# A change to a kernel

A Trainium2 kernel in raw Bass. Each change is traced through the code before it is run; then its result is given, and at the end why.

## The inputs

From the reference program:

~~~python
D_MODEL = 1024
BATCH = 1
SEQ = 1024
DEPTH = 1
N_BRANCH = 4
BW = 256
EPS = 1e-6
RWKV_HEADS = 4
RWKV_HEAD = BW // RWKV_HEADS
RWKV_DECAY_LORA = 64
RWKV_A_LORA = 64
RWKV_SHIFT_WIDTH = 3 * BW + RWKV_DECAY_LORA + RWKV_A_LORA
RWKV_LN_EPS = 64e-5
HGRN_HEADS = 4
HGRN_EXPAND = BW // HGRN_HEADS
HGRN_VHEAD = BW // HGRN_HEADS
HGRN_CHUNK = 64
RET_HEADS = 4
RET_VHEAD = BW // RET_HEADS
RET_QKHEAD = RET_VHEAD // 2
RET_QK = RET_HEADS * RET_QKHEAD
RET_CHUNK = 128
ROPE_BASE = 10000.0
LRU_BLOCKS = 4
LRU_BLOCK = BW // LRU_BLOCKS
CONV_WIDTH = 4
LRU_C = 8.0
IN_SPLITS = (
    BW, BW, BW, RWKV_DECAY_LORA, RWKV_A_LORA, BW,
    BW, BW, BW, BW,
    RET_QK, RET_QK, BW, BW,
    BW, BW,
    N_BRANCH * D_MODEL,
)
IN_WIDTH = sum(IN_SPLITS)
kernel_name = "hybrid_rwkv7_hgrn2_retnet_rglru_trunk"
~~~

The reference program's inputs, by name, type and shape:

~~~text
x: float32 [1, 1024, 1024]
c: float32 [1, 1024]
norm_g: float32 [1, 1024]
w_mod: float32 [1, 1024, 3072]
b_mod: float32 [1, 3072]
w_in: float32 [1, 1024, 7552]
rwkv_mu: float32 [1, 896]
rwkv_w0: float32 [1, 256]
rwkv_w2: float32 [1, 64, 256]
rwkv_a0: float32 [1, 256]
rwkv_a2: float32 [1, 64, 256]
rwkv_kk: float32 [1, 256]
rwkv_ka: float32 [1, 256]
rwkv_rk: float32 [1, 256]
rwkv_ln_g: float32 [1, 256]
rwkv_ln_b: float32 [1, 256]
hgrn_lb: float32 [1, 256]
hgrn_norm_g: float32 [1, 256]
ret_norm_g: float32 [1, 256]
lru_conv_w: float32 [1, 4, 256]
lru_conv_b: float32 [1, 256]
lru_wa: float32 [1, 4, 64, 64]
lru_ba: float32 [1, 256]
lru_wx: float32 [1, 4, 64, 64]
lru_bx: float32 [1, 256]
lru_lam: float32 [1, 256]
w_branch: float32 [1, 4, 256, 1024]
w_out: float32 [1, 1024, 1024]
final_g: float32 [1024]
~~~

## The kernel

This version passes the check below. Parts that the changes do not touch are left out, as marked.

~~~python
from contextlib import ExitStack
import numpy as np
import concourse.bass as bass
from concourse import mybir
F32 = mybir.dt.float32
F32R = mybir.dt.float32r
ACT = mybir.ActivationFunctionType
ALU = mybir.AluOpType
P = 128
T = 1024
D = 1024
BW = 256
KT = D // P
HALF = 512
NT = T // P
C = 64
RET_SCALE = 32 ** -0.5
EPS = 1e-6
RWKV_LN_EPS = 64e-5
LEVELS = (64, 32, 16, 8, 4, 2, 1)
NLOW = 6
AR, AK, AV, AWA, AG = 0, 2, 4, 6, 7
BQ, BF, BI, BG = 9, 11, 13, 15
CQ, CK, CV, CG = 17, 18, 19, 21
DX, DG = 23, 25
MG = 27
PARAMS = (("c", 8), ("norm_g", 8), ("b_mod", 16), ("mu", 7), ("w0", 2), ("a0", 2), ("kk", 2), ("ka", 2),
          ("rk", 2), ("ln_g", 2), ("ln_b", 2), ("lb", 2), ("hgrn_g", 2), ("ret_g", 2), ("conv_w", 8),
          ("conv_b", 2), ("ba", 2), ("bx", 2), ("lam", 2), ("eps", 1), ("ln_eps", 1), ("gamma_c", 1))
TABLES = (("ident", 128), ("blockones", 128), ("perm", 128), ("xi", 128), ("zeta", 128), ("decay", 512),
          ("low", NLOW * 32), ("m_rwkv", 128), ("lev", 6 * 64), ("up1", 64), ("eye64", 64), ("ret_head", 4))
def columns(fields):
    at, n = {}, 0
    for name, k in fields:
        at[name] = (n, n + k)
        n += k
    return at, n
PCOL, NPAR = columns(PARAMS)
TCOL, NTAB = columns(TABLES)
PROJ = {DX: 0, DX + 1: 1, DG: 2, DG + 1: 3, AR: 8, AR + 1: 9, AK: 10, AK + 1: 11, AV: 12, AV + 1: 13, AWA: 16,
        CQ: 20, CK: 21, CG: 6, CG + 1: 7, CV: 6, CV + 1: 7, BI: 10, BI + 1: 11, BQ: 0, BQ + 1: 1, AG: 2, AG + 1: 3, BG: 10, BG + 1: 11}
TIME_MAJOR = {CV: (22, 0), CV + 1: (22, 1), BI: (8, 0), BI + 1: (8, 1)}
GATED = (DG, DG + 1, CG, CG + 1, AG, AG + 1, BG, BG + 1)
BULK_D = [DX, DX + 1, DG, DG + 1]
BULK_A = [AR, AR + 1, AK, AK + 1, AV, AV + 1, AWA]
BULK_C = [CQ, CK, CV, CV + 1, CG, CG + 1]
BULK_B = [BF, BF + 1, AG, AG + 1, BI, BI + 1, BQ, BQ + 1, BG, BG + 1]
MERGE_BRANCHES = (3, 2, 0, 1)
MERGE_TILES = [(b, m) for b in MERGE_BRANCHES for m in (4, 5, 6, 7, 2, 3, 0, 1)]
BULK = (BULK_D + BULK_A + BULK_C + [MG + 8 * b + m for b, m in MERGE_TILES[:16]] + BULK_B
        + [MG + 8 * b + m for b, m in MERGE_TILES[16:]])
BULK_AT = {ct: n for n, ct in enumerate(BULK)}
Y_SLOT = {3: 2, 2: 6, 0: 2, 1: 10}
MERGED = 16
def build(nc, ins, out_d):
    x_d, w_mod_d, w_in_d, w_branch_d, w_out_d = (ins[n] for n in ("x", "w_mod", "w_in", "w_branch", "w_out"))
    with ExitStack() as ctx:
        def sb(name, shape, dt=F32):
            return ctx.enter_context(nc.sbuf_tensor(name, shape, dt))
        def sem(name):
            return ctx.enter_context(nc.semaphore(name))
        counts = {}
        def after(s):
            counts[s.name] = counts.get(s.name, 0) + 1
            return counts[s.name]
# ... lines 66 to 102 left out
        s_squares = sem("squares")
# ... lines 104 to 108 left out
        s_kz_tm_ready = sem("kz_tm_ready")
        s_ret_r_ready = sem("ret_r_ready")
        s_ret_q_ready = sem("ret_q_ready")
        s_ret_p_ready = sem("ret_p_ready")
# ... lines 113 to 142 left out
        s_b_z_ready = sem("b_z_ready")
        s_b_o_ready = sem("b_o_ready")
        s_b_s_ready = sem("b_s_ready")
        s_b_p_ready = sem("b_p_ready")
        s_b_scores_done = sem("b_scores_done")
        s_b_o_done = sem("b_o_done")
# ... lines 149 to 185 left out
        s_b_k_sig = sem("b_k_sig")
        s_b_gate_landed = sem("b_gate_landed")
        s_xr_landed = [sem(f"xr_landed{i}") for i in range(4)]
        s_final_g_landed = sem("final_g_landed")
# ... lines 190 to 195 left out
        s_vector_step = sem("vector_step")
# ... lines 197 to 208 left out
        slots = sb("slots", [P, 24, T])
# ... lines 210 to 216 left out
        bank = [ctx.enter_context(nc.psum_tensor(f"bank{i}", [P, HALF], F32)) for i in range(8)]
        def slot(i):
            return slots[:, i, :]
        def pair(i):
            return slots[:, i:i + 2, :]
        def pc(name, j=0):
            a = PCOL[name][0] + j
            return par[:, a:a + 1]
        def pcs(name):
            a, b = PCOL[name]
            return par[:, a:b]
        def tb(name):
            a, b = TCOL[name]
            return tab[:, a:b]
        def st(a, n):
            return stage[:, a:a + n]
# ... lines 233 to 260 left out
        def m13(h):
            return m_all[:, h % 2, 0, h // 2, :]
        def m24(h):
            return m_all[:, h % 2, 1, h // 2, :]
        xx = st(3844, 512).rearrange("p (a h t) -> p a h t", a=2, h=4)
        G = st(4356, 128)
# ... lines 267 to 280 left out
        OUT_W = (12, 13, 14, 15, 8, 9, 0, 1)
        def over(name, at, dt=F32):
            return nc.alloc_sbuf_tensor_at(name, [P, T], dt, offset=at)[:, :]
# ... lines 284 to 297 left out
        def _(sp):
            sp.dma_start(par[:, :], ins["params"]).then_inc(s_params_landed, 16)
            for i in range(NT // 2):
                sp.dma_start(slot(MERGED + i), x_d[0, i * P:(i + 1) * P, :]).then_inc(s_x_landed[i], 16)
# ... lines 302 to 306 left out
            for i in range(NT // 2, NT):
                sp.dma_start(slot(MERGED + i), x_d[0, i * P:(i + 1) * P, :]).then_inc(s_x_landed[i], 16)
            merge = 0
            for bi, ct in enumerate(BULK):
                if bi == 1:
                    for src, dst in ((ins["tables"][:, P:], tab[:, P:]), (ins["wa2"], wa2[:, :]),
                                     (ins["reset64"], reset)):
                        sp.dma_start(dst, src).then_inc(s_tables_landed, 16)
                    sp.wait_ge(s_lru_w_zero, 1)
                    for g, name in enumerate(("lru_wa", "lru_wx")):
                        for q in range(4):
                            j, r = q // 2, slice(64 * (q % 2), 64 * (q % 2) + 64)
                            sp.dma_start(lru_w[r, 2 * g + j, r], ins[name][0, q, :, :]).then_inc(
                                s_lru_w_landed, 16)
                for p in range(2):
# ... lines 322 to 326 left out
                if ct >= MG:
                    b, m = MERGE_TILES[merge]
                    if merge >= 2:
                        sp.wait_ge(s_br_done, 2 * (merge - 1))
                    src = w_branch_d[0, b, :, m * P:(m + 1) * P]
                    sp.dma_start(w_branch[merge % 2][:, :, :], src.rearrange("(k p) c -> p k c", p=P)).then_inc(
                        s_w_branch_landed[merge % 2], 16)
                    merge += 1
        @block.gpsimd
        def _(pool):
            nc.gpsimd.memset(lru_w[:, :, :], 0.0).then_inc(s_lru_w_zero, 1)
            def split_out_w(k):
                pool.wait_ge(s_x_landed[k], 32)
                if k < 4:
                    pool.wait_ge(s_y_ready[1], 4)
                else:
                    pool.wait_ge(s_gate_acc, 8)
                nc.gpsimd.tensor_copy(out_w_hi[k], out_w_raw[k]).then_inc(s_pool_step, 1)
                pool.wait_ge(s_pool_step, after(s_pool_step))
                nc.gpsimd.tensor_tensor(out_w_lo[k], out_w_raw[k], out_w_hi[k].bitcast(F32), ALU.subtract).then_inc(s_out_w_ready, 1)
# ... lines 347 to 377 left out
        def _(pe):
            mm = pe.matmul
            state = {"bi": 0, "merge": 0, "piece": 0, "turned": 0, "after_merge": False}
            def project(count):
                for _ in range(count):
# ... lines 383 to 385 left out
                    if state["after_merge"]:
                        pe.wait_ge(s_merged, 2 * state["merge"])
                        pe.wait_ge(s_evac, 2 * bi)
                        state["after_merge"] = False
# ... lines 390 to 394 left out
            def turn_tile(ct):
                bi = BULK_AT[ct]
                for n in range(2):
                    pe.wait_ge(s_evac, 2 * bi + n + 1)
                    for i4 in range(4):
                        last = pe.transpose(bank[(0 if bi % 2 == 0 else 2) + n][:, i4 * P:(i4 + 1) * P],
                                            slot(PROJ[ct])[:, n * HALF + i4 * P:n * HALF + (i4 + 1) * P], ident)
                    last.then_inc(s_tm_turned, 1)
                state["turned"] += 1
# ... lines 404 to 427 left out
            def project_part(part):
                bi = state["bi"]
                if part == 0:
                    pe.wait_ge(s_evac, 2 * bi - 2)
                    if BULK[bi - 2] in TIME_MAJOR:
                        pe.wait_ge(s_tm_ready, 4)
                stream(bi, BULK[bi], (0, 1) if bi % 2 == 0 else (2, 3), (part,))
            def fill(count):
                for _ in range(count):
                    merge_piece(state["piece"] % 10)
                    state["piece"] += 1
            def merge_piece(piece):
                bi, mi = state["bi"], state["merge"]
                if piece < 8:
                    if piece == 0:
# ... lines 443 to 456 left out
                if n == 1:
                    state["merge"] += 1
                    state["after_merge"] = True
            pe.wait_ge(s_ident_landed, 16)
# ... lines 461 to 509 left out
            def head_sums(src, turn):
                for j in range(2):
                    pe.wait_ge(s_squares, 2 * turn + j + 1)
                    for n in range(2):
                        mm(bank[4 + 2 * j + n][:, :], blockones,
                           slot(src + j)[:, n * HALF:(n + 1) * HALF], start=True, stop=True).then_inc(s_head_sums, 1)
# ... lines 516 to 534 left out
            v_c = pair(22).rearrange("p a t -> p (a t)").rearrange("p (i c) -> p i c", i=NT)
            pe.wait_ge(s_kz_tm_ready, 2)
            pe.wait_ge(s_ret_r_ready, 1)
            def ret_scores(i):
                pe.wait_ge(s_ret_q_ready, i + 1)
                if i >= 2:
                    pe.wait_ge(s_ret_p_ready, i - 1)
                mm(bank[5 + i % 2][:, :], slot(21)[:, i * P:(i + 1) * P], ret_q[i % 2], start=True, stop=True).then_inc(s_ret_s_done, 1)
            ret_scores(0)
            for i in range(NT):
                ts = slice(i * P, (i + 1) * P)
                if i + 1 < NT:
                    ret_scores(i + 1)
                mm(bank[4][:, 0:256], kz_tm[:, i, :], v_c[:, i, :], start=True, stop=True).then_inc(s_ret_kv_done, 1)
                project_part(i % 4)
                pe.wait_ge(s_ret_p_ready, i + 1)
                if i:
                    pe.wait_ge(s_ret_o_ready, i)
                for j in range(2):
                    mm(bank[7][:, j * P:(j + 1) * P], ret_r[:, j * P:(j + 1) * P], slot(16)[:, ts], start=True,
                       stop=False, skip_group_check=True)
                    for h in (2 * j, 2 * j + 1):
                        last = mm(bank[7][64 * (h % 2):64 * (h % 2) + 64, j * P:(j + 1) * P],
                                  v_c[:, i, 64 * h:64 * h + 64], ret_p[i % 2][:, h, :], start=False, stop=True,
                                  skip_group_check=True)
                last.then_inc(s_ret_o_done, 1)
                if i + 1 < NT:
                    pe.wait_ge(s_ret_r_ready, i + 2)
            fill(2)
            head_sums(16, 1)
            fill(2)
            pe.wait_ge(s_roots, 8)
            def turn(o, src):
                return pe.transpose(o, src, ident)
            def rwkv_products(i):
                ts = slice(i * P, (i + 1) * P)
                if i:
                    pe.wait_ge(s_a_y_ready, 2 * i)
                    pe.wait_ge(s_a_g_ready, 4 * i)
                pe.wait_ge(s_a_ends_ready, i + 1)
                turn(bank[4][:, 0:128], slot(12)[:, ts])
                turn(bank[4][:, 128:256], slot(13)[:, ts])
                for j in range(2):
                    turn(bank[4][:, 256 + j * P:384 + j * P], a_r[:, 2 * j:2 * j + 2, 0, :])
                turn(bank[5][:, 0:128], b_end[:, 0:2, :]).then_inc(s_a_tm1_done, 1)
                turn(bank[5][:, 128:256], b_end[:, 2:4, :])
# ... lines 581 to 600 left out
            def each(f):
                for h in range(4):
                    for c in range(2):
                        last = f(h, slice(64 * c, 64 * c + 64), c)
                return last
# ... lines 606 to 689 left out
            for i in range(NT):
                ts = slice(i * P, (i + 1) * P)
                pe.wait_ge(s_b_z_ready, i + 1)
                if i:
                    pe.wait_ge(s_b_o_ready, i)
                    pe.wait_ge(s_b_s_ready, 2 * i + 1)
                    pe.wait_ge(s_b_p_ready, i)
# ... lines 697 to 721 left out
                pe.wait_ge(s_b_s_ready, 2 * i + 1)
                for h in range(4):
                    j, r = h // 2, slice(64 * (h % 2), 64 * (h % 2) + 64)
                    hc = slice(64 * h, 64 * h + 64)
                    def o(a, b):
                        return bank[7][r, j * P + a:j * P + b]
                    mm(o(0, 128), h_s[r, j * 64:j * 64 + 64], h_qe[r, j, :], start=True, stop=False,
                       skip_group_check=True)
                    last = mm(o(0, 128), v_b[:, i, hc], h_p[:, h, :], start=False, stop=True, skip_group_check=True)
                last.then_inc(s_b_o_done, 1)
                pe.wait_ge(s_b_ke_ready, i + 1)
                for h in range(4):
                    j, r = h // 2, slice(64 * (h % 2), 64 * (h % 2) + 64)
                    hc = slice(64 * h, 64 * h + 64)
                    last = mm(bank[6][r, 384 + j * 64:448 + j * 64], ke_tm[:, hc], v_b[:, i, hc], start=True, stop=True)
                last.then_inc(s_b_snew_done, 1)
                fill(6 if i + 1 < NT else 3)
            pe.wait_ge(s_b_s_ready, 17)
            pe.wait_ge(s_squares, 8)
            for n in range(2):
                for j in range(2):
                    mm(bank[4 + 2 * j + n][:, :], blockones, slot(12 + j)[:, n * HALF:(n + 1) * HALF],
                       start=True, stop=True).then_inc(s_head_sums, 1)
            fill(83)
            pe.wait_ge(s_gate_acc, 8)
            pe.wait_ge(s_roots, 16)
            pe.wait_ge(s_ones2_ready, 1)
            for n in range(2):
                mm(bank[4 + n][:, :], ones2, slot(3)[:, n * HALF:(n + 1) * HALF], start=True, stop=True).then_inc(s_gate_done, 1)
            pe.wait_ge(s_out_w_ready, KT)
            pe.wait_ge(s_gate_read, 2)
            for tt in range(NT):
                for n in range(2):
                    bk = bank[(2 * tt + n) % 8]
                    if tt >= 4:
                        pe.wait_ge(s_out_read, 2 * (tt - 4) + n + 1)
                    if n == 0:
                        pe.wait_ge(s_merged_lo_ready, tt + 1)
                    for k in range(KT):
                        for q, (m, w) in enumerate(((merged_hi, out_w_hi), (merged_lo, out_w_hi),
# ... lines 762 to 767 left out
        def _(act):
            act.dma_start(ident, ins["tables"][:, 0:P]).then_inc(s_ident_landed, 16)
            def halves(n):
                return slice(n * HALF, (n + 1) * HALF)
            act.wait_ge(s_params_landed, 16)
            nc.scalar.activation(cond, pcs("c"), ACT.Silu).then_inc(s_cond_ready, 1)
            act.wait_ge(s_cond_ready, after(s_cond_ready))
            def squares_of_x(n):
                for i in range(4 * n, 4 * n + 4):
                    act.wait_ge(s_x_landed[i], 16)
                    nc.scalar.activation(scratch, slot(MERGED + i), ACT.Square, accum_out=ssq[:, i:i + 1])\
                        .then_inc(s_x_squares, 1)
                    act.wait_ge(s_x_squares, after(s_x_squares))
                half = slice(4 * n, 4 * n + 4)
                nc.scalar.activation(rs[:, half], ssq[:, half], ACT.Sqrt, scale=1.0 / D, bias=pc("eps"))\
                    .then_inc(s_x_rms, 1)
                act.wait_ge(s_x_rms, after(s_x_rms))
            def normalise_x(n):
                act.wait_ge(s_rs_ready, n + 1)
                for i in range(4 * n, 4 * n + 4):
                    nc.scalar.activation(slot(MERGED + i), slot(MERGED + i), ACT.Copy, scale=rs[:, i:i + 1])\
                        .then_inc(s_xn_ready, 1)
                    act.wait_ge(s_xn_ready, after(s_xn_ready))
# ... lines 791 to 794 left out
            for u in range(16):
                n, k = u // 8, u % 8
                act.wait_ge(s_hn_f32_ready, u + 1)
                nc.scalar.activation(hn_hi[:, k, halves(n)], hn_f32[u % 4], ACT.Copy).then_inc(s_hn_hi_ready, 1)
                act.wait_ge(s_hn_hi_ready, after(s_hn_hi_ready))
            act.wait_ge(s_lam_abs, 1)
# ... lines 801 to 804 left out
            act.wait_ge(s_lb_exp, after(s_lb_exp))
            state = {"bi": 0, "merge": 0}
            def evac(count):
                for _ in range(count):
# ... lines 809 to 811 left out
                    for n in range(2):
                        act.wait_ge(s_proj_done, 2 * bi + n + 1)
                        src = bank[banks[n]][:, :]
                        if ct in (BF, BF + 1):
                            nc.scalar.activation(b_f_raw[ct - BF][:, halves(n)], src, ACT.Copy).then_inc(s_evac, 1)
                            act.wait_ge(s_evac, after(s_evac))
                        else:
                            nc.scalar.activation(slot(PROJ[ct])[:, halves(n)], src,
                                                 ACT.Silu if ct in GATED else ACT.Copy).then_inc(s_evac, 1)
                            act.wait_ge(s_evac, after(s_evac))
                    state["bi"] += 1
            def evac_turned(ct, turned):
                bi = BULK_AT[ct]
                s0, j = TIME_MAJOR[ct]
                dst = pair(s0).rearrange("p a t -> p (a t)").rearrange("p (i c) -> p i c", i=NT)
                for n in range(2):
                    act.wait_ge(s_tm_turned, 2 * turned + n + 1)
                    nc.scalar.activation(dst[:, 4 * n:4 * n + 4, j * P:(j + 1) * P],
                                         bank[(0 if bi % 2 == 0 else 2) + n][:, :].rearrange("p (i c) -> p i c", c=P),
                                         ACT.Copy).then_inc(s_tm_ready, 1)
                    act.wait_ge(s_tm_ready, after(s_tm_ready))
            def merge_gate():
                bi, mi = state["bi"], state["merge"]
                for n in range(2):
                    act.wait_ge(s_proj_done, 2 * bi + n + 1)
                    if mi:
                        act.wait_ge(s_merged, 2 * (mi - 1) + n + 1)
                    nc.scalar.activation(sig[n], bank[n][:, :], ACT.Sigmoid).then_inc(s_evac, 1)
                    act.wait_ge(s_evac, after(s_evac))
                state["bi"] += 1
                state["merge"] += 1
            act.wait_ge(s_mod_read, 2)
            evac(4)
            for j in range(2):
                for g, bias in enumerate(("ba", "bx")):
                    for n in range(2):
                        act.wait_ge(s_gates_done, 4 * j + 2 * g + n + 1)
                        dst = slot(j) if g == 0 else slot(14 + j)
                        nc.scalar.activation(dst[:, halves(n)], bank[4 + 2 * g + n][:, :], ACT.Sigmoid,
                                             bias=pc(bias, j)).then_inc(s_gates_ready, 1)
                        act.wait_ge(s_gates_ready, after(s_gates_ready))
# ... lines 853 to 868 left out
            for j in range(2):
                for g, bias in enumerate(("w0", "a0")):
                    for n in range(2):
                        act.wait_ge(s_gates_done, 8 + 4 * j + 2 * g + n + 1)
                        dst = slot(j) if g == 0 else slot(14 + j)
                        nc.scalar.activation(dst[:, halves(n)], bank[4 + 2 * g + n][:, :], ACT.Sigmoid,
                                             bias=pc(bias, j)).then_inc(s_gates_ready, 1)
                        act.wait_ge(s_gates_ready, after(s_gates_ready))
            for j in range(2):
                act.wait_ge(s_a_kk_ready, j + 1)
                nc.scalar.activation(slot(18 + j), slot(4 + j), ACT.Square).then_inc(s_squares, 1)
                act.wait_ge(s_squares, after(s_squares))
            act.dma_start(slot(16), ins["cos"]).then_inc(s_cos_landed, 16)
            act.dma_start(slot(17), ins["sin"]).then_inc(s_sin_landed, 16)
            evac(1)
            for j in range(2):
                for n in range(2):
                    act.wait_ge(s_head_sums, 2 * j + n + 1)
                    nc.scalar.activation(slot(18 + j)[:, halves(n)], bank[4 + 2 * j + n][:, :], ACT.Sqrt)\
                        .then_inc(s_roots, 1)
                    act.wait_ge(s_roots, after(s_roots))
# ... lines 890 to 899 left out
            for i in range(NT):
# ... lines 901 to 905 left out
                if i % 4 == 3:
                    evac(1)
            def squares(src, tmp):
                for j in range(2):
                    nc.scalar.activation(slot(tmp + j), slot(src + j), ACT.Square).then_inc(s_squares, 1)
                    act.wait_ge(s_squares, after(s_squares))
            def roots(tmp, turn, scale, eps):
                for j in range(2):
                    act.wait_ge(s_head_sums, 4 * turn + 2 * j + 2)
                    for n in range(2):
                        nc.scalar.activation(slot(tmp + j)[:, halves(n)], bank[4 + 2 * j + n][:, :],
                                             ACT.Sqrt, scale=scale, bias=pc(eps)).then_inc(s_roots, 1)
                        act.wait_ge(s_roots, after(s_roots))
            def decays(i):
# ... lines 920 to 932 left out
                act.wait_ge(s_a_e_ready, after(s_a_e_ready))
            squares(18, 16)
            decays(0)
            roots(16, 1, 1.0 / 64, "eps")
            for i in range(NT):
# ... lines 938 to 942 left out
                act.wait_ge(s_a_tm_ready, after(s_a_tm_ready))
                merge_gate()
                act.wait_ge(s_a_p_done, i + 1)
                nc.scalar.activation(p_sb, bank[4][:, 0:256], ACT.Copy).then_inc(s_a_p_ready, 1)
# ... lines 947 to 961 left out
                if i + 1 < NT:
                    decays(i + 1)
                merge_gate()
            act.wait_ge(s_a_y_ready, 16)
            act.wait_ge(s_a_g_ready, 32)
# ... lines 967 to 970 left out
            act.wait_ge(s_merged, 32)
            act.dma_start(st(4352, T), ins["reset128"]).then_inc(s_reset128_landed, 16)
            for j in range(2):
                act.wait_ge(s_b_f_ready, j + 1)
# ... lines 975 to 977 left out
            act.wait_ge(s_a_centred, 4)
            squares(4, 6)
            act.wait_ge(s_a_rk_ready, 2)
            evac(1)
# ... lines 982 to 991 left out
                act.wait_ge(s_a_bonus_read, 2 * j + 2)
                nc.scalar.activation(slot(12 + j), b_f_raw[j], ACT.Sigmoid, scale=-1.0).then_inc(s_b_k_sig, 1)
                act.wait_ge(s_b_k_sig, after(s_b_k_sig))
            evac(2)
            for i in range(NT):
                act.wait_ge(s_b_scores_done, 2 * i + 1)
                nc.scalar.activation(ke_tm, bank[6][:, 0:256], ACT.Copy).then_inc(s_b_ke_ready, 1)
                act.wait_ge(s_b_ke_ready, after(s_b_ke_ready))
                act.wait_ge(s_b_o_done, i + 1)
                nc.scalar.activation(pair(6)[:, :, i * P:(i + 1) * P],
                                     bank[7][:, 0:256].rearrange("p (j t) -> p j t", j=2), ACT.Copy)\
                    .then_inc(s_b_o_ready, 1)
                act.wait_ge(s_b_o_ready, after(s_b_o_ready))
                if i + 1 < NT:
                    act.wait_ge(s_b_d_ready, i + 2)
                    nc.scalar.activation(dz[:, :, :, :], dz[:, :, :, :], ACT.Exp).then_inc(s_b_e_ready, 1)
                    act.wait_ge(s_b_e_ready, after(s_b_e_ready))
                    merge_gate()
            squares(6, 12)
            merge_gate()
            for n in range(2):
                for j in range(2):
                    act.wait_ge(s_head_sums, 12 + 2 * n + j + 1)
                    nc.scalar.activation(slot(12 + j)[:, halves(n)], bank[4 + 2 * j + n][:, :], ACT.Sqrt,
                                         scale=1.0 / 64, bias=pc("eps")).then_inc(s_roots, 1)
                    act.wait_ge(s_roots, after(s_roots))
            act.wait_ge(s_y_ready[1], 4)
            act.dma_start(slot(2), ins["b_gate"].partition_broadcast(P)).then_inc(s_b_gate_landed, 16)
            for k in range(KT):
                if k >= 4:
                    act.wait_ge(s_gate_acc, k - 3)
                    merge_gate()
                act.dma_start(gate_w[k % 4], w_mod_d[0, k * P:(k + 1) * P, 2 * D:3 * D]).then_inc(
                    s_w_mod_landed[k % 4], 16)
                act.dma_start(out_w_raw[k], w_out_d[0, k * P:(k + 1) * P, :]).then_inc(s_x_landed[k], 16)
            for _ in range(4):
                merge_gate()
            act.dma_start(xr[0], x_d[0, 0:P, :]).then_inc(s_xr_landed[0], 16)
            act.dma_start(final_g, ins["final_g"].partition_broadcast(P)).then_inc(s_final_g_landed, 16)
            def split_merged(tt):
                if tt >= 2:
                    act.wait_ge(s_out_done, 2 * (tt - 1))
                nc.scalar.activation(merged_hi[tt % 2].rearrange("p (k t) -> p k t", t=P),
                                     slots[:, MERGED:MERGED + KT, tt * P:(tt + 1) * P], ACT.Copy)\
                    .then_inc(s_merged_hi_ready, 1)
                act.wait_ge(s_merged_hi_ready, after(s_merged_hi_ready))
            act.wait_ge(s_merged, 64)
            split_merged(0)
            split_merged(1)
            for i in range(1, 4):
                act.dma_start(xr[i], x_d[0, i * P:(i + 1) * P, :]).then_inc(s_xr_landed[i], 16)
            for tt in range(NT):
                if tt + 2 < NT:
                    split_merged(tt + 2)
                act.wait_ge(s_h_ready, 2 * tt + 2)
                nc.scalar.activation(fin_squares, xr[tt % 4], ACT.Square, accum_out=ssq2[:, tt:tt + 1])\
                    .then_inc(s_h_squares, 1)
                act.wait_ge(s_h_squares, after(s_h_squares))
# ... lines 1050 to 1061 left out
        def _(dve):
            def halves(n):
                return slice(n * HALF, (n + 1) * HALF)
            MUL, ADD, SUB, MAX = ALU.mult, ALU.add, ALU.subtract, ALU.max
# ... lines 1066 to 1107 left out
            for u in range(17):
# ... lines 1109 to 1117 left out
                if u % 2 == 1:
                    v = u - 1
                    dve.wait_ge(s_hn_hi_ready, v + 1)
                    o = (slice(None), v % 8, halves(v // 8))
                    nc.vector.tensor_tensor(hn_lo[o], hn_f32[v % 4], hn_hi[o].bitcast(F32), SUB)\
                        .then_inc(s_hn_even_ready, 1)
# ... lines 1124 to 1208 left out
            for j in range(2):
                nc.vector.tensor_scalar(slot(4 + j), slot(10 + j), pc("kk", j), None, MUL).then_inc(s_a_kk_ready, 1)
                dve.wait_ge(s_a_kk_ready, after(s_a_kk_ready))
            for j in range(2):
                dve.wait_ge(s_gates_ready, 8 + 4 * (j + 1))
                a, k, ld = slot(14 + j), slot(10 + j), slot(j)
                nc.vector.tensor_scalar(slot(22 + j), a, 1.0, pc("ka", j), SUB, MUL).then_inc(s_vector_step, 1)
                dve.wait_ge(s_vector_step, after(s_vector_step))
                nc.vector.scalar_tensor_tensor(out=k, in0=slot(22 + j), scalar=1.0, in1=k, op0=ADD, op1=MUL)\
                    .then_inc(s_vector_step, 1)
                dve.wait_ge(s_vector_step, after(s_vector_step))
                nc.vector.tensor_scalar(ld, ld, float(-np.exp(-0.5)), None, MUL).then_inc(s_vector_step, 1)
                dve.wait_ge(s_vector_step, after(s_vector_step))
                dve.wait_ge(s_tables_landed, TAB_DMAS)
                nc.vector.tensor_tensor_scan(slot(22 + j), reset, ld, 0.0, MUL, ADD).then_inc(s_vector_step, 1)
                dve.wait_ge(s_vector_step, after(s_vector_step))
                nc.vector.tensor_copy(ld, slot(22 + j)).then_inc(s_a_b_ready, 1)
                dve.wait_ge(s_a_b_ready, after(s_a_b_ready))
            for j in range(2):
                dve.wait_ge(s_roots, 2 * j + 2)
                n, kk, a = slot(18 + j), slot(4 + j), slot(14 + j)
                nc.vector.tensor_scalar(n, n, 1e-12, None, MAX).then_inc(s_vector_step, 1)
                dve.wait_ge(s_vector_step, after(s_vector_step))
                nc.vector.reciprocal(n, n).then_inc(s_vector_step, 1)
                dve.wait_ge(s_vector_step, after(s_vector_step))
                nc.vector.scalar_tensor_tensor(out=kk, in0=kk, scalar=-1.0, in1=n, op0=MUL, op1=MUL)\
                    .then_inc(s_vector_step, 1)
                dve.wait_ge(s_vector_step, after(s_vector_step))
                nc.vector.scalar_tensor_tensor(out=a, in0=kk, scalar=-1.0, in1=a, op0=MUL, op1=MUL)\
                    .then_inc(s_a_norms_used, 1)
                dve.wait_ge(s_a_norms_used, after(s_a_norms_used))
            dve.wait_ge(s_cos_landed, 16)
            dve.wait_ge(s_sin_landed, 16)
            for q in range(2):
                for n in range(2):
                    dve.wait_ge(s_rot_done, 2 * q + n + 1)
                    s = slot(20 + q)[:, halves(n)]
                    nc.vector.tensor_tensor(rope_tmp[n], bank[4 + 2 * q + n][:, :], slot(17)[:, halves(n)], MUL)\
                        .then_inc(s_vector_step, 1)
                    dve.wait_ge(s_vector_step, after(s_vector_step))
                    nc.vector.tensor_tensor(s, s, slot(16)[:, halves(n)], MUL).then_inc(s_vector_step, 1)
                    dve.wait_ge(s_vector_step, after(s_vector_step))
                    nc.vector.tensor_tensor(s, s, rope_tmp[n], ADD).then_inc(s_vector_step, 1)
                    dve.wait_ge(s_vector_step, after(s_vector_step))
            def by_chunk(ap):
                return ap.rearrange("p (i t) -> p i t", t=P)
            def over_chunks(name):
                return tb(name).unsqueeze(1).to_broadcast([P, NT, P])
# ... lines 1257 to 1261 left out
            dve.wait_ge(s_vector_step, after(s_vector_step))
            nc.vector.memset(ret_r, 0.0).then_inc(s_ret_r_ready, 1)
            dve.wait_ge(s_ret_r_ready, after(s_ret_r_ready))
            heads = tb("ret_head").unsqueeze(2)
            def ret_mask_q(i):
                q_all = slot(20)[:, i * P:(i + 1) * P].unsqueeze(1).to_broadcast([P, 4, P])
                if i >= 2:
                    dve.wait_ge(s_ret_s_done, i - 1)
                nc.vector.tensor_tensor(ret_q[i % 2], q_all, heads.to_broadcast([P, 4, P]), MUL)\
                    .then_inc(s_ret_q_ready, 1)
                dve.wait_ge(s_ret_q_ready, after(s_ret_q_ready))
            ret_mask_q(0)
            ret_mask_q(1)
            for i in range(NT):
                dve.wait_ge(s_ret_kv_done, i + 1)
                nc.vector.tensor_tensor(ret_kv.rearrange("p (h v) -> p h v", h=4),
                                        bank[4][:, 0:256].rearrange("p (h v) -> p h v", h=4),
                                        heads.to_broadcast([P, 4, C]), MUL).then_inc(s_vector_step, 1)
                dve.wait_ge(s_vector_step, after(s_vector_step))
                if i >= 2:
                    dve.wait_ge(s_ret_o_done, i - 1)
                dve.wait_ge(s_ret_s_done, i + 1)
                nc.vector.tensor_tensor(ret_p[i % 2].rearrange("p h t -> p (h t)"), bank[5 + i % 2][:, :],
                                        tb("decay"), MUL).then_inc(s_ret_p_ready, 1)
                dve.wait_ge(s_ret_p_ready, after(s_ret_p_ready))
                if i + 2 < NT:
                    ret_mask_q(i + 2)
                dve.wait_ge(s_ret_o_done, i + 1)
                nc.vector.scalar_tensor_tensor(out=ret_r, in0=ret_r, scalar=pc("gamma_c"), in1=ret_kv,
                                               op0=MUL, op1=ADD).then_inc(s_ret_r_ready, 1)
                dve.wait_ge(s_ret_r_ready, after(s_ret_r_ready))
            def normed(o, tmp, turn, gain, g, final):
                for j in range(2):
                    dve.wait_ge(s_roots, 4 * turn + 2 * j + 2)
                    nc.vector.reciprocal(slot(tmp + j), slot(tmp + j)).then_inc(s_vector_step, 1)
                    dve.wait_ge(s_vector_step, after(s_vector_step))
                    nc.vector.tensor_tensor(slot(o + j), slot(o + j), slot(tmp + j), MUL).then_inc(s_vector_step, 1)
                    dve.wait_ge(s_vector_step, after(s_vector_step))
                    nc.vector.scalar_tensor_tensor(out=slot(g + j), in0=slot(o + j), scalar=pc(gain, j),
                                                   in1=slot(g + j), op0=MUL, op1=MUL).then_inc(final, 1)
                    dve.wait_ge(final, after(final))
            nc.vector.memset(Ep[:, :, 0:1], 1.0).then_inc(s_a_starts_ready, 1)
            dve.wait_ge(s_a_starts_ready, after(s_a_starts_ready))
            state = {"merge": 0}
            def merge():
                mi = state["merge"]
                b, m = MERGE_TILES[mi]
                bi = BULK_AT[MG + 8 * b + m]
                for n in range(2):
                    dve.wait_ge(s_evac, 2 * bi + n + 1)
                    dve.wait_ge(s_br_done, 2 * mi + n + 1)
                    o = slot(MERGED + m)[:, halves(n)]
                    if mi == 4 and n == 0:
                        dve.wait_ge(s_y_ready[2], 2)
                    if mi < 8:
                        nc.vector.tensor_tensor(o, sig[n], bank[2 + n][:, :], MUL).then_inc(s_merged, 1)
                        dve.wait_ge(s_merged, after(s_merged))
                    else:
                        nc.vector.tensor_tensor(sig[n], sig[n], bank[2 + n][:, :], MUL).then_inc(s_vector_step, 1)
                        dve.wait_ge(s_vector_step, after(s_vector_step))
                        nc.vector.tensor_tensor(o, o, sig[n], ADD).then_inc(s_merged, 1)
                        dve.wait_ge(s_merged, after(s_merged))
                state["merge"] += 1
            nc.vector.memset(G, 0.0).then_inc(s_a_g_zero, 1)
            dve.wait_ge(s_a_g_zero, after(s_a_g_zero))
            def prep(i):
                tsl = slice(i * P, (i + 1) * P)
                def four(s):
                    return pair(s)[:, :, tsl].rearrange("p j (c t) -> p j c t", t=C)
                def jc(ap):
                    return ap.rearrange("p (j c) t -> p j c t", c=2)
# ... lines 1333 to 1351 left out
            for i in range(NT):
# ... lines 1353 to 1359 left out
                def heads_of(a, par):
                    return xx[:, a, :, :].rearrange("p (j o) t -> p j o t", o=2)[:, :, par, :]
# ... lines 1362 to 1369 left out
                def lev(l):
                    return tb("lev")[:, l * C:(l + 1) * C].unsqueeze(1).to_broadcast([P, 4, C])
# ... lines 1372 to 1380 left out
                for l in range(1, 6):
# ... lines 1382 to 1391 left out
                    if i == 0 and l < 5:
                        j, n = (l - 1) // 2, (l - 1) % 2
                        dve.wait_ge(s_roots, 4 + l)
                        q = slot(16 + j)[:, halves(n)]
                        nc.vector.reciprocal(q, q).then_inc(s_ret_norm_ready, 1)
                        dve.wait_ge(s_ret_norm_ready, after(s_ret_norm_ready))
                merge()
                for c in range(2):
                    n = 2 * i + c
# ... lines 1401 to 1423 left out
                if i + 1 < NT:
                    prep(i + 1)
                merge()
            for j in range(2):
                dve.wait_ge(s_b_f_sig, j + 1)
# ... lines 1429 to 1433 left out
            for j in range(2):
                for n in range(2):
                    dve.wait_ge(s_a_mean_done, 2 * j + n + 1)
                    y = slot(4 + j)[:, halves(n)]
                    nc.vector.scalar_tensor_tensor(out=y, in0=bank[4 + 2 * j + n][:, :], scalar=-1.0 / 64,
                                                   in1=y, op0=MUL, op1=ADD).then_inc(s_a_centred, 1)
# ... lines 1440 to 1467 left out
            for j in range(2):
# ... lines 1469 to 1476 left out
                for n in range(2):
                    dve.wait_ge(s_a_bonus_done, 2 * j + n + 1)
                    nc.vector.tensor_tensor(q[:, halves(n)], slot(12 + j)[:, halves(n)],
                                            bank[4 + 2 * j + n][:, :], MUL).then_inc(s_a_bonus_read, 1)
                    dve.wait_ge(s_a_bonus_read, after(s_a_bonus_read))
# ... lines 1482 to 1495 left out
            def decayed(i):
                tsl = slice(i * P, (i + 1) * P)
                dve.wait_ge(s_b_e_ready, i + 1)
                q, k = pair(0)[:, :, tsl], pair(12)[:, :, tsl]
                for li, hl in enumerate(LEVELS):
                    zz = dz[:, li, :, :].rearrange("p j (n s) -> p j n s", s=2 * hl)
                    kk = k.rearrange("p j (n s) -> p j n s", s=2 * hl)
                    qq = q.rearrange("p j (n s) -> p j n s", s=2 * hl)
                    nc.vector.tensor_tensor(zz[:, :, :, 0:hl], zz[:, :, :, 0:hl], kk[:, :, :, 0:hl], MUL)\
                        .then_inc(s_vector_step, 1)
                    dve.wait_ge(s_vector_step, after(s_vector_step))
                    nc.vector.tensor_tensor(zz[:, :, :, hl:2 * hl], zz[:, :, :, hl:2 * hl],
                                            qq[:, :, :, hl:2 * hl], MUL).then_inc(s_vector_step, 1)
                    dve.wait_ge(s_vector_step, after(s_vector_step))
                nc.vector.tensor_copy(e_last, dz[:, 7, :, P - 1:P].rearrange("p j t -> p (j t)"))\
                    .then_inc(s_vector_step, 1)
                dve.wait_ge(s_vector_step, after(s_vector_step))
                nc.vector.tensor_tensor(h_qe, dz[:, 7, :, :], q, MUL).then_inc(s_vector_step, 1)
                dve.wait_ge(s_vector_step, after(s_vector_step))
                nc.vector.tensor_tensor(dz[:, 8, :, :], dz[:, 8, :, :], k, MUL).then_inc(s_b_z_ready, 1)
                dve.wait_ge(s_b_z_ready, after(s_b_z_ready))
            decayed(0)
            for i in range(NT):
# ... lines 1519 to 1541 left out
                        dve.wait_ge(s_vector_step, after(s_vector_step))
                for nb in range(4):
                    r = slice(32 * nb, 32 * nb + 32)
                    nc.vector.tensor_copy(h_p[r, :, 32 * nb:32 * nb + 32], h_diag[r, :, :])\
                        .then_inc(s_vector_step if nb < 3 else s_b_p_ready, 1)
                    dve.wait_ge(s_vector_step if nb < 3 else s_b_p_ready, after(s_vector_step if nb < 3 else s_b_p_ready))
                if i + 1 < NT:
                    exponents(i + 1)
                dve.wait_ge(s_b_snew_done, i + 1)
                for j in range(2):
                    nc.vector.scalar_tensor_tensor(out=h_s[:, j * 64:(j + 1) * 64],
                                                   in0=h_s[:, j * 64:(j + 1) * 64],
                                                   scalar=e_last[:, j:j + 1],
                                                   in1=bank[6][:, 384 + j * 64:448 + j * 64], op0=MUL,
                                                   op1=ADD).then_inc(s_b_s_ready, 1)
                    dve.wait_ge(s_b_s_ready, after(s_b_s_ready))
                if i + 1 < NT:
                    decayed(i + 1)
                merge()
            for j in range(2):
                nc.vector.scalar_tensor_tensor(out=slot(10 + j), in0=slot(6 + j), scalar=pc("hgrn_g", j),
                                               in1=slot(10 + j), op0=MUL, op1=MUL).then_inc(s_vector_step, 1)
                dve.wait_ge(s_vector_step, after(s_vector_step))
            for n in range(2):
                for j in range(2):
                    dve.wait_ge(s_roots, 12 + 2 * n + j + 1)
                    q, y = slot(12 + j)[:, halves(n)], slot(10 + j)[:, halves(n)]
                    nc.vector.reciprocal(q, q).then_inc(s_vector_step, 1)
                    dve.wait_ge(s_vector_step, after(s_vector_step))
                    nc.vector.tensor_tensor(y, y, q, MUL).then_inc(s_y_ready[1], 1)
                    dve.wait_ge(s_y_ready[1], after(s_y_ready[1]))
            nc.vector.memset(ones2, 1.0).then_inc(s_ones2_ready, 1)
            dve.wait_ge(s_ones2_ready, after(s_ones2_ready))
            for k in range(KT):
                if k >= 4:
                    merge()
                dve.wait_ge(s_w_mod_landed[k % 4], 32 + 16 * (k // 4 + 1))
                if k == 0:
                    nc.vector.tensor_scalar(slot(3), gate_w[0], cond[:, 0:1], None, MUL).then_inc(s_gate_acc, 1)
                    dve.wait_ge(s_gate_acc, after(s_gate_acc))
                else:
                    nc.vector.scalar_tensor_tensor(out=slot(3), in0=gate_w[k % 4],
                                                   scalar=cond[:, k:k + 1], in1=slot(3), op0=MUL, op1=ADD)\
                        .then_inc(s_gate_acc, 1)
                    dve.wait_ge(s_gate_acc, after(s_gate_acc))
            for _ in range(4):
                merge()
            dve.wait_ge(s_b_gate_landed, 16)
            for n in range(2):
                dve.wait_ge(s_gate_done, n + 1)
                nc.vector.tensor_tensor(slot(2)[:, halves(n)], slot(2)[:, halves(n)], bank[4 + n][:, :], ADD)\
                    .then_inc(s_gate_read, 1)
                dve.wait_ge(s_gate_read, after(s_gate_read))
            def split_merged(tt):
                dve.wait_ge(s_merged_hi_ready, tt + 1)
                tt_hi = merged_hi[tt % 2].rearrange("p (k t) -> p k t", t=P)
                nc.vector.tensor_tensor(merged_lo[tt % 2].rearrange("p (k t) -> p k t", t=P),
                                        slots[:, MERGED:MERGED + KT, tt * P:(tt + 1) * P],
                                        tt_hi.bitcast(F32), SUB).then_inc(s_merged_lo_ready, 1)
                dve.wait_ge(s_merged_lo_ready, after(s_merged_lo_ready))
# ... lines 1602 to 1604 left out
            for i in range(NT):
                dve.wait_ge(s_xr_landed[i % 4], 16 * (i // 4 + 1))
                for n in range(2):
                    dve.wait_ge(s_out_done, 2 * i + n + 1)
                    tmp = fin_tmp[:, halves(n)]
                    nc.vector.tensor_tensor(tmp, bank[(2 * i + n) % 8][:, :], slot(2)[:, halves(n)], MUL)\
                        .then_inc(s_out_read, 1)
                    dve.wait_ge(s_out_read, after(s_out_read))
                    nc.vector.tensor_tensor(xr[i % 4][:, halves(n)], xr[i % 4][:, halves(n)], tmp, ADD)\
                        .then_inc(s_h_ready, 1)
                    dve.wait_ge(s_h_ready, after(s_h_ready))
# ... lines 1616 to 1623 left out
TAB_DMAS = 48
# ... lines 1625 to 1661 left out
def kernel(**inputs):
# ... lines 1663 to 1666 left out
    def cols(v):
        return v.reshape(-1, P).T
    fields = {
        "c": cols(a["c"]), "norm_g": cols(a["norm_g"]), "b_mod": cols(a["b_mod"][0, :2 * D]), "mu": cols(a["rwkv_mu"]),
        "w0": cols(a["rwkv_w0"]), "a0": cols(a["rwkv_a0"]), "kk": cols(a["rwkv_kk"]), "ka": cols(a["rwkv_ka"]),
        "rk": cols(a["rwkv_rk"]), "ln_g": cols(a["rwkv_ln_g"]), "ln_b": cols(a["rwkv_ln_b"]), "lb": cols(a["hgrn_lb"]),
        "hgrn_g": cols(a["hgrn_norm_g"]), "ret_g": cols(a["ret_norm_g"]), "conv_w": cols(a["lru_conv_w"]),
# ... lines 1674 to 1677 left out
    arrays = {
        "x": a["x"], "w_mod": a["w_mod"], "w_in": a["w_in"], "w_branch": a["w_branch"], "w_out": a["w_out"],
        "params": np.concatenate([fields[n] for n, _ in PARAMS], 1), "wa2": np.concatenate([a["rwkv_w2"][0], a["rwkv_a2"][0]], 0),
        "lru_wa": a["lru_wa"], "lru_wx": a["lru_wx"], "b_gate": a["b_mod"][0, 2 * D:], "final_g": a["final_g"],
        "tables": consts["tables"], "cos": consts["cos"], "sin": consts["sin"],
        "reset64": consts["reset64"], "reset128": consts["reset128"],
# ... lines 1684 to 1686 left out
    ins = {n[3:]: nc.dram_tensor(n, v.shape, F32, kind="ExternalInput").ap() for n, v in arrays.items()}
    out = nc.dram_tensor("out", (1, T, D), F32, kind="ExternalOutput").ap()
    build(nc, ins, out)
    r = _run(nc, [arrays], core_ids=[0])
    return r.results[0]["out"]
~~~

## The check

Each version is built for the chip and then run in the instruction-level simulator with its race detector on. The run must end, and the outputs must be finite and agree with the reference within bounds. A version can fail by a data race, a semaphore race, a deadlock, NaN or inf, wrong values, a read of memory that it has not written, or a refusal by the build. The simulator fills memory that was never written with NaN and refuses most reads of bytes that still belong to an earlier tile.

## Change 1, to the kernel above

~~~diff
--- before.py
+++ after.py
@@ -550,6 +550,7 @@
                 pe.wait_ge(s_ret_p_ready, i + 1)
                 if i:
                     pe.wait_ge(s_ret_o_ready, i)
+                    pe.wait_ge(s_ret_r_ready, i + 1)
                 for j in range(2):
                     mm(bank[7][:, j * P:(j + 1) * P], ret_r[:, j * P:(j + 1) * P], slot(16)[:, ts], start=True,
                        stop=False, skip_group_check=True)
@@ -558,8 +559,6 @@
                                   v_c[:, i, 64 * h:64 * h + 64], ret_p[i % 2][:, h, :], start=False, stop=True,
                                   skip_group_check=True)
                 last.then_inc(s_ret_o_done, 1)
-                if i + 1 < NT:
-                    pe.wait_ge(s_ret_r_ready, i + 2)
             fill(2)
             head_sums(16, 1)
             fill(2)
@@ -737,9 +736,9 @@
                 last.then_inc(s_b_snew_done, 1)
                 fill(6 if i + 1 < NT else 3)
             pe.wait_ge(s_b_s_ready, 17)
-            pe.wait_ge(s_squares, 8)
             for n in range(2):
                 for j in range(2):
+                    pe.wait_ge(s_squares, 6 + 2 * n + j + 1)
                     mm(bank[4 + 2 * j + n][:, :], blockones, slot(12 + j)[:, n * HALF:(n + 1) * HALF],
                        start=True, stop=True).then_inc(s_head_sums, 1)
             fill(83)
@@ -1007,14 +1006,18 @@
                     nc.scalar.activation(dz[:, :, :, :], dz[:, :, :, :], ACT.Exp).then_inc(s_b_e_ready, 1)
                     act.wait_ge(s_b_e_ready, after(s_b_e_ready))
                     merge_gate()
-            squares(6, 12)
-            merge_gate()
+            for n in range(2):
+                for j in range(2):
+                    nc.scalar.activation(slot(12 + j)[:, halves(n)], slot(6 + j)[:, halves(n)], ACT.Square)\
+                        .then_inc(s_squares, 1)
+                    act.wait_ge(s_squares, after(s_squares))
             for n in range(2):
                 for j in range(2):
                     act.wait_ge(s_head_sums, 12 + 2 * n + j + 1)
                     nc.scalar.activation(slot(12 + j)[:, halves(n)], bank[4 + 2 * j + n][:, :], ACT.Sqrt,
                                          scale=1.0 / 64, bias=pc("eps")).then_inc(s_roots, 1)
                     act.wait_ge(s_roots, after(s_roots))
+            merge_gate()
             act.wait_ge(s_y_ready[1], 4)
             act.dma_start(slot(2), ins["b_gate"].partition_broadcast(P)).then_inc(s_b_gate_landed, 16)
             for k in range(KT):
@@ -1226,15 +1229,12 @@
                 dve.wait_ge(s_a_b_ready, after(s_a_b_ready))
             for j in range(2):
                 dve.wait_ge(s_roots, 2 * j + 2)
-                n, kk, a = slot(18 + j), slot(4 + j), slot(14 + j)
+                n, kk = slot(18 + j), slot(4 + j)
                 nc.vector.tensor_scalar(n, n, 1e-12, None, MAX).then_inc(s_vector_step, 1)
                 dve.wait_ge(s_vector_step, after(s_vector_step))
                 nc.vector.reciprocal(n, n).then_inc(s_vector_step, 1)
                 dve.wait_ge(s_vector_step, after(s_vector_step))
                 nc.vector.scalar_tensor_tensor(out=kk, in0=kk, scalar=-1.0, in1=n, op0=MUL, op1=MUL)\
-                    .then_inc(s_vector_step, 1)
-                dve.wait_ge(s_vector_step, after(s_vector_step))
-                nc.vector.scalar_tensor_tensor(out=a, in0=kk, scalar=-1.0, in1=a, op0=MUL, op1=MUL)\
                     .then_inc(s_a_norms_used, 1)
                 dve.wait_ge(s_a_norms_used, after(s_a_norms_used))
             dve.wait_ge(s_cos_landed, 16)
@@ -1290,6 +1290,10 @@
                 nc.vector.scalar_tensor_tensor(out=ret_r, in0=ret_r, scalar=pc("gamma_c"), in1=ret_kv,
                                                op0=MUL, op1=ADD).then_inc(s_ret_r_ready, 1)
                 dve.wait_ge(s_ret_r_ready, after(s_ret_r_ready))
+                if i < 2:
+                    nc.vector.scalar_tensor_tensor(out=slot(14 + i), in0=slot(4 + i), scalar=-1.0,
+                                                   in1=slot(14 + i), op0=MUL, op1=MUL).then_inc(s_vector_step, 1)
+                    dve.wait_ge(s_vector_step, after(s_vector_step))
             def normed(o, tmp, turn, gain, g, final):
                 for j in range(2):
                     dve.wait_ge(s_roots, 4 * turn + 2 * j + 2)
@@ -1557,7 +1561,7 @@
                     dve.wait_ge(s_b_s_ready, after(s_b_s_ready))
                 if i + 1 < NT:
                     decayed(i + 1)
-                merge()
+                    merge()
             for j in range(2):
                 nc.vector.scalar_tensor_tensor(out=slot(10 + j), in0=slot(6 + j), scalar=pc("hgrn_g", j),
                                                in1=slot(10 + j), op0=MUL, op1=MUL).then_inc(s_vector_step, 1)
@@ -1570,6 +1574,7 @@
                     dve.wait_ge(s_vector_step, after(s_vector_step))
                     nc.vector.tensor_tensor(y, y, q, MUL).then_inc(s_y_ready[1], 1)
                     dve.wait_ge(s_y_ready[1], after(s_y_ready[1]))
+            merge()
             nc.vector.memset(ones2, 1.0).then_inc(s_ones2_ready, 1)
             dve.wait_ge(s_ones2_ready, after(s_ones2_ready))
             for k in range(KT):
~~~

### Trace

1. The hunks in order.
 - PE retention loop: `pe.wait_ge(s_ret_r_ready, i + 1)` moves from the end of trip i-1 to just before the bank 7 matmuls of trip i.
 - PE HGRN tail: `s_squares >= 8` becomes `6 + 2n + j + 1` before each of four matmuls (banks 4, 6, 5, 7).
 - ACT tail: `squares(6, 12)` (two full-width squares) becomes four half-width squares; `merge_gate()` moves after the four Sqrt activations.
 - DVE rwkv norms: the multiply into slot(14+j) is removed; the kk multiply now increments `s_a_norms_used`.
 - DVE retention loop: for i = 0, 1 the multiply into slot(14+i) is added.
 - DVE HGRN loop: the last `merge()` leaves the loop.
 - DVE: that `merge()` reappears after the y normalisation.

2. Retention wait. The old order had trip i-1 end with `s_ret_r_ready >= i+1`. The memset gives 1 and trip k's update gives k+2, so trip i needs i+1. What ran after the old wait and now runs before it is `ret_scores(i+1)`, the kv matmul into bank 4 columns 0:256, and `project_part(i % 4)`. Does the kv matmul of trip i overwrite bank 4 before DVE has read trip i-1's kv? DVE trip i-1 reads bank 4 into `ret_kv`, then writes `ret_p[(i-1)%2]`, incrementing `s_ret_p_ready` to i. PE in trip i-1 waited `s_ret_p_ready >= (i-1)+1 = i` before its bank 7 matmuls. DVE waits each step complete, so the read of bank 4 precedes that increment. Closed for bank 4: at i=1, `s_ret_p_ready >= 1` follows the kv read of trip 0.

3. `ret_scores(i+1)` writes bank 5+(i+1)%2. It waits `s_ret_q_ready >= i+2` and, for i+1 >= 2, `s_ret_p_ready >= i`. The bank was last read by DVE when making ret_p(i-1), which gives count i. At i=1, `ret_scores(2)` writes bank 5 after `s_ret_p_ready >= 1`. It reads ret_q[0], whose rewrite waits `s_ret_s_done`. The old end-of-trip wait is not needed here. `project_part` touches banks 0 to 3 and keeps its own waits for evacuation; retention r never touched those banks.

4. The read of ret_r: trip i waits i+1, which is the update of trip i-1. Trip 0 relies on the wait of 1 before the loop. The overwrite of ret_r by trip i waits `s_ret_o_done >= i+1`. Bank 7 is written after `s_ret_o_ready >= i`. After the loop, the last old wait was for i = 6 (value 8), and the new one for i = 7 is also 8. Could a wait cycle arise? DVE trip i-1's update needs `s_ret_o_done >= i`, already issued by PE trip i-1. No cycle.

5. The added multiply at DVE trips 0 and 1: `out=slot(14+i)` from slot(4+i) and slot(14+i), slots 14, 15, 4, 5. Who reads slot 14/15 between the norms and the loop? Gate sigmoids wrote them under `s_gates_ready`, with DVE reading a in the preceding loop. Slots 4 and 5 hold -kk, written by DVE itself and waited. The consumer of a*kk is presumably `prep`, on DVE after the loop, in program order with completed waits. Does anything in the retention phase write or read slots 14/15? `PROJ` maps no column tile to 14 or 15; the turned v tiles use 22 and 23. Lines 1257 to 1261 are left out. An ACT or PE reader gated by `s_a_norms_used` could exist in left-out lines. Its old increment marked the end of the reads of slots 18/19 (norm n); n's last read is the kk multiply, so the count still covers slot 18+j. The name, norms used, fits a release of slots 18/19: CV/xi outputs or pair(18), which `squares(18, 16)` later reads as retention's output, written by ACT in lines 901 to 905. That release stays right with one fewer instruction.

6. Could a left-out cross-engine reader of slot 14/15 run without an order after the new write? PE's `rwkv_products` prints turns of slots 12, 13, `a_r` and `b_end`, gated on `s_a_ends_ready`, produced by DVE's prep later. ACT's `decays(0)` handles exponentials of the cumulative slots. Its body is left out, but `decays` runs after `squares(18, 16)`, which needs the retention outputs; those need DVE's trip 6 as ret_r(7) follows trip 6's update, and trips 0 and 1 are complete by then. So either reader sees the new product. The multiply also has two SBUF inputs, both starting at partition 0, legal for VectorE.

7. Does the added multiply delay anything PE waits on circularly? It waits on nothing foreign. The `s_vector_step` counts are taken in program order through `after`, on DVE alone in the printed lines, so no constant breaks.

8. HGRN tail squares. Before: squares(…) calls count 2 (kk), 2 (retention), 2 (`squares(4, 6)`), giving 6, then 2 for HGRN. Now four increments: 7, 8, 9, 10 in order (n,j) = (0,0), (0,1), (1,0), (1,1). PE waits 7 for n=0,j=0; 8 for (0,1); 9 for (1,0); 10 for (1,1), each reading slot(12+j) in halves n. The match is exact. No later `s_squares` wait is printed.

9. Is slot 12 free when ACT squares it? The input slots 6/7 were written by ACT with waits. Slots 12/13 are read by DVE's `decayed(7)`. ACT's last `s_b_o_done >= 8` follows PE's use of h_qe and h_p of trip 7, whose `s_b_z_ready >= 8` wait comes at the end of `decayed(7)`. The write is closed. The Sqrt overwrites slot(12+j) half n after `s_head_sums >= 12+2n+j+1`, issued after the corresponding matmul. The squares all complete before any Sqrt.

10. Banks 4 to 7 in PE's tail: `s_b_s_ready >= 17` stands before them, with the last DVE read of bank 6. Bank 7's trip 7 read by ACT precedes the squares on ACT's queue, and bank 7 is the fourth matmul, behind `s_squares >= 10`; bank 6 is second. Bank 4/5 reads in `h_diag` by DVE precede `s_b_s_ready` 17.

11. Now the merge order. ACT's loop calls `merge_gate` for i < 7 (7 gates), then squares, Sqrts, then the eighth gate. DVE merges 7 in the loop, then the y norms, then the eighth. PE: after the loop, four head-sum matmuls, then `fill(83)`. Does PE block on the eighth merge before the head sums? PE's `fill(6)` seven times and `fill(3)` make 45 pieces in the loop. Head sums wait only on `s_b_s_ready` and `s_squares`, both independent of the eighth gate.

12. Does PE's fill in the loop need the eighth gate's evacuation? Pieces come ten per merge: 8 projection, 2 branch. The A phase consumed some too, with `fill(2)` twice and head sums before it. The DVE side total is 16 A merges, 7 loop, 1 moved, 4 in the gate loop, 4 after: 32, and ACT 16 + 7 + 1 + 4 + 4 = 32. The HGRN loop's 45 plus 83 make 128, against 16 merges = 160 pieces for the second half, so, if no `fill` is left out of the loop, 32 are filled before the HGRN loop. On that count, at trip 7's end it is 32 + 45 = 77, so 7 merges are complete and 7 pieces of the eighth issued. The eighth merge's gate thus needs only piece 80 and later, issued in `fill(83)` after the head sums. PE's seven pieces depend on merge 7 at most, which DVE does inside its loop at i = 6. No cycle.

13. Does the branch choice need y? MERGE_BRANCHES = (3, 2, 0, 1): the eighth of this half is branch 0, which needs no y[1]; branch 1 begins with the ninth of the half, after `s_y_ready[1]`. The DVE y step needs only `s_roots` 13 to 16; ACT produces them before the gate. ACT then runs the gate, which needs PE's `fill(83)` and the seventh merge, all available, and `s_merged` for mi-1.

14. After it, ACT's `s_y_ready[1] >= 4` and the DMA of slot(2): is slot 2 still being read by the eighth merge's branch-0 matmuls? `Y_SLOT[0] = 2`, so y of branch 0 lives in slots 2/3. Before the change, DVE's eighth merge preceded y_ready, so the increment of `s_y_ready[1]` to 4 proved `s_br_done` of the eighth merge, and with it that slots 2 and 3 had been read. Now y_ready reaches 4 before `merge()`. ACT's own `merge_gate` waits only `s_proj_done` for the gate projection, pieces 0 to 7, and `s_merged` for the previous merge. The branch matmuls are pieces 8 and 9, after the projection.

15. Follow that: after the gate evacuation ACT meets `s_y_ready[1] >= 4` (already satisfied) and issues `act.dma_start(slot(2), ins["b_gate"]...)`. Meanwhile PE runs pieces 8 and 9 of the eighth merge, reading slot(2) and slot(3) as branch 0's y. Does a printed wait between them exist? The DMA waits on nothing else. gate_w DMAs follow, unwaited for k < 4. The next ACT wait that proves a merge is `s_gate_acc`, after the DMA. So nothing orders the read of slot 2 with the DMA's write. On DVE, the `slot(3)` write comes after `merge()`, which waits `s_br_done`, so slot 3 is safe.

16. Forecast: the retention and norms moves close, and the squares counts match. The moved `merge()` removes the only printed edge from the eighth merge's branch matmuls to the DMA into slot 2. The race detector is expected to report that write against PE's reads; wrong values would come second.

Verdict before the run: it fails with a data race (chance of passing: 7 in 100).

### Result

The version failed with a data race.

~~~text
RaceCondition: Single-core race (core 0)
READ(slots) without proper synchronization with prior op WRITE(slots) which is Activation instruction #310, but this READ is only synchronized with Activation instructions through #309.
Prior Instruction I-9023 : ACT Activation wait:S[b_o_done]>=8 out=[dt.float32@slots_set+7040:[[24576, 128], [1024, 2], [1, 128]]] in=[dt.float32@bank7_set:[[512, 128], [1, 256]], 0, 1, 0] func=ActivationFunctionType.Copy  update:S[b_o_ready]++1
Current Instruction I-11677 : DVE TensorScalarPtr wait:S[b_s_ready]>=17 out=[dt.float32@slots_set+10240:[[24576, 128], [1, 1024]]] in=[dt.float32@slots_set+6144:[[24576, 128], [1, 1024]], dt.float32@par_set+55:[[78, 128], [1, 1]], dt.float32@slots_set+10240:[[24576, 128], [1, 1024]]] op0=AluOpType.mult reverse0=False op1=AluOpType.mult reverse1=False apply_transpose=False is_tensor_scalar_addr=False is_scalar_tensor_tensor=True is_tensor_tensor_scan=False negate_second_output=False  update:S[vector_step]++1
~~~

## Trying a fix

I-11677 is DVE's `hgrn_g` multiply, reading slot 6 (offset 6144). I-9023 is ACT's trip 7 copy of bank 7 into `pair(6)`, starting at 7040 = 6144 + 7*128 and taking `s_b_o_ready` to 8. DVE is ordered only through Activation #309. Formerly the last `merge()` in the HGRN loop waited for the eighth gate's `s_evac`, issued after that copy; moving `merge()` below the normalisation removed the edge, and `s_b_s_ready` does not replace it. DVE needs `s_b_o_ready >= 8` before the multiply. The same move causes the fault of steps 14 and 15: ACT's DMA into slot 2 can pass branch 0's matmuls. `s_merged >= 48`, after 24 merges, restores that order before all the tail DMAs.

~~~diff
--- before.py
+++ after.py
@@ -1020,4 +1020,5 @@
             merge_gate()
             act.wait_ge(s_y_ready[1], 4)
+            act.wait_ge(s_merged, 48)
             act.dma_start(slot(2), ins["b_gate"].partition_broadcast(P)).then_inc(s_b_gate_landed, 16)
             for k in range(KT):
@@ -1563,4 +1564,5 @@
                     decayed(i + 1)
                     merge()
+            dve.wait_ge(s_b_o_ready, NT)
             for j in range(2):
                 nc.vector.scalar_tensor_tensor(out=slot(10 + j), in0=slot(6 + j), scalar=pc("hgrn_g", j),
~~~

The first wait covers all eight ACT copies before DVE reads slots 6 and 7. The second follows 16 + 7 + 1 merges, each behind `s_br_done`, so slot 2 is no longer being read. ACT has already evacuated the eighth gate, and PE's pieces 8 and 9 need neither DMA, so no wait cycle appears. The remaining risk is a left-out use of slots 14 and 15, or another left-out dependence on the moved merge. Chance of passing: 85 in 100.

The patched version passed the check.

The run confirms that both waits together pass the check; no run tested either alone, and it was not run on a chip. The `s_b_o_ready` wait cures the reported read. No message showed the slot 2 race, whose PE reads lie in left-out lines. `s_merged >= 48` also holds back the `gate_w` and `out_w_raw` DMAs until the eighth merge is done, as `s_y_ready[1] >= 4` did before the change. Whether those DMAs need that order cannot be told from the printed lines.

## Why change 1 failed

The Trainium skill's architecture overview has engines run in parallel and meet only through semaphores, so a read needs a wait that proves the write. Before the change, the trip-7 `merge()` supplied it. `s_b_snew_done` does not: PE got there through ACT's earlier `ke_tm` copy. Without the wait a chip could read stale values in slots 6 and 7, and then corrupt slots 10 and 11; not run.

The trace in hindsight. The forecast was right, but by another pair: the trace blamed the DMA into slot(2), not the read of slot 6. Steps 14 and 15 decided it.

Step 13, "needs only `s_roots` 13 to 16", is false: the y step first reads slots 6 and 7, so it also needs `s_b_o_ready` 8. Step 16's expected report, "that write against PE's reads", is false: the message names DVE's read and ACT's copy. Step 12, "piece 80 and later", is false: by its own count, starting from zero, the eighth merge's remaining pieces are 77 to 79. Its "32 are filled before the HGRN loop" is inferred from the totals and assumes that the left-out lines 697 to 721 hold no `fill`.

To carry over. When a call holding waits is moved later on one engine, list every instruction it now follows and find which producer's completion its waits had also proved for each operand, including operands the call itself never touches. Do the same for every instruction on another engine that waits on an increment which the call used to precede.
